# A change to a kernel

A Trainium2 kernel in raw Bass. Each change is traced through the code before it is run; then its result is given, and at the end why.

## The inputs

From the reference program:

~~~python
D_MODEL = 1024
BATCH = 1
SEQ = 512
DEPTH = 2
CTX_LEN = 256
GRID_W = 64
MIX_W = D_MODEL
FOURIER_W = MIX_W // 4
FOURIER_GROUPS = 4
FOURIER_GD = FOURIER_W // FOURIER_GROUPS
POOL_W = MIX_W // 4
POOL_WINDOWS = (2, 4, 8, 16)
POOL_GD = POOL_W // len(POOL_WINDOWS)
ATTN_W = MIX_W - FOURIER_W - POOL_W
QK_DIM = 64
V_DIM = 2 * QK_DIM
N_HEADS = ATTN_W // V_DIM
QK_W = N_HEADS * 2 * QK_DIM
Q_BLOCK = 128
ROPE_THETA = 10000.0
EPS = 1e-6
A_OFF = 0
B_OFF = A_OFF + FOURIER_W
Q_OFF = B_OFF + POOL_W
K_OFF = Q_OFF + QK_W
V_OFF = K_OFF + QK_W
G_OFF = V_OFF + ATTN_W
IN_W = G_OFF + MIX_W
HEAD_DIM = 128
RET_HEADS = D_MODEL // (2 * HEAD_DIM)
RET_DK = HEAD_DIM
RET_DV = HEAD_DIM
HGRN_HEADS = D_MODEL // (2 * HEAD_DIM)
HGRN_DK = HEAD_DIM
HGRN_DV = HEAD_DIM
RET_WIDTH = RET_HEADS * RET_DV
HGRN_WIDTH = HGRN_HEADS * HGRN_DV
MIX_WIDTH = RET_WIDTH + HGRN_WIDTH
RET_QK_W = RET_HEADS * RET_DK
HGRN_QK_W = HGRN_HEADS * HGRN_DK
IN_COLS = sum(SPLIT_SIZES)
D_FF = 2816
def setup_inputs(seed=0):
    out = dict(first_inputs(seed))
    for name, value in second_inputs(seed + 1).items():
        if name != "x":
            out[name + "_2"] = value
    return out
def setup_inputs(seed=0):
    import zlib
    import numpy as np
    out = dict(_drawn_inputs(seed))
    spreads = {}
    factors = {'norm_g': 3.99,
     'qk_norm_g': 8.0,
     'lam_vecs': 4.487,
     'subln_g': 7.383,
     'ret_norm_w_2': 26.189,
     'hgrn_norm_w_2': 27.146,
     'hgrn_lb_logits_2': 8.0,
     'norm1_w_2': 6.784,
     'norm2_w_2': 7.677,
     'ada_b_2': 3.791,
     'conv_b_2': 47.022,
     'final_norm_w_2': 7.33}
    for name, (base, spread) in spreads.items():
        noise = np.random.default_rng([zlib.crc32(name.encode()), seed]).standard_normal(out[name].shape)
        drawn = base * np.exp(spread * noise) if base else spread * noise
        out[name] = jnp.asarray(drawn.astype(out[name].dtype))
    for name, factor in factors.items():
        out[name] = (out[name] * factor).astype(out[name].dtype)
    return out
~~~

## The kernel

This version passes the check below. Parts that the changes do not touch are left out, as marked.

~~~python
import math
from collections import namedtuple
import numpy as np
import concourse.bass as bass
from concourse import mybir
F32 = mybir.dt.float32
F32R = mybir.dt.float32r
BF16 = mybir.dt.bfloat16
I32 = mybir.dt.int32
ALU = mybir.AluOpType
ACT = mybir.ActivationFunctionType
AX = mybir.AxisListType.X
P = 128
D = 1024
KT = D // P
TX = 512
TC = 256
TA = TX + TC
EPS = 1e-6
GRID_W = 64
QK = 64
HEADS = 4
FF = 2816
FFH = FF // P // 2
BLOCK = 32
LEVELS = (1, 2, 4, 8, 16, 32, 64)
# ... lines 27 to 33 left out
X_, C_ = slice(0, TX), slice(TX, TA)
HALVES = (slice(0, QK), slice(QK, P))
LENGTHS = (((0, TX), (TX, TC)), ((0, TX),))
# ... lines 37 to 46 left out
    at, places = 0, {}
# ... lines 48 to 52 left out
def lay_out(inputs):
# ... lines 54 to 62 left out
    for which, name in enumerate(("w_pool", "w_fourier")):
        for l in range(2):
            for g in range(4):
                half = HALVES[g % 2]
                blocks[half, l, which, g // 2, half] = a[name][l, g]
    laid["group_weights"] = blocks
    first = a["w_mod"][0][:, 0:2 * D].reshape(KT, P, 2, MOD_SLOTS, MOD_ROWS * P)
# ... lines 70 to 74 left out
FX, FC = TX // 2 + 1, TC // 2 + 1
def tables():
# ... lines 77 to 87 left out
    out = {"squares": np.stack([t[k] for k in square], 1)}
    f4 = np.float32
    rows = TX // GRID_W
    row = np.repeat(np.arange(rows), GRID_W).astype(f4)
# ... lines 92 to 106 left out
    out["dft_ctx"] = dft(TC)
# ... lines 108 to 121 left out
    at = np.arange(P)
# ... lines 123 to 143 left out
SIGNALS = """
# ... lines 145 to 150 left out
    mod_landed0 mod_landed1 mod_done
    vector_step scalar_step
    eps_set conditions_ready lam_dots lam_exp lam_ready
    first_mod_product first_mod_copied first_mod_turned norm_gain_ready
    squares_summed last_squared norm_summed norm_rooted norm_inverted norm_spread normed h_high h_low_v
    f_fold f_folded f_paired f_turned f_copied f_mixed f_moved f_product f_evened f_stored
# ... lines 157 to 163 stand in the diff
    bound_max bound_exp bounds_ready layer_vectors_ready
    r_rotated r_turned r_keys_in r_scored r_decayed r_state r_state_in r_combined r_stored
    g_key g_grown g_scored g_taken g_spread
    g_near g_near_in g_far_grown g_keys_turned g_keys_in g_state g_state_in g_combined
    conv_linear conv_silu ffn_low
    early_squared early_high early_low early_summed early_spent early_scaled bias_product bias_reduced bias_summed bias_ready early_moved
# ... lines 170 to 178 left out
def unit(l, h, q):
    return l * HEADS * QUERIES[0] + h * QUERIES[l] + q
class Kernel:
    def __init__(self, nc, dram):
        self.nc, self.dram = nc, dram
        self.sem = Signals(*(nc.alloc_semaphore(name) for name in SIGNALS))
# ... lines 185 to 192 left out
        self.col, self.columns = VECTOR_PLACES
# ... lines 194 to 198 left out
    def place(self, name, shape, dt=F32, at=None):
        size = 4
        for n in shape[1:]:
            size *= n
        t = self.nc.alloc_sbuf_tensor_at(name, shape, dt, offset=self.top if at is None else at)
        if at is None:
            self.top += (size + 31) // 32 * 32
        return t
    def place_shared(self):
        self.top = 16640
        self.xT = self.place("xT", [P, KT, TA])
        self.squares = self.place("squares", [P, 5, P])
        self.ident, self.ones, self.ones_half, self.dft_c, self.dft_ns = (self.squares[:, k, :] for k in range(5))
# ... lines 212 to 219 left out
        self.lower = self.top
        self.ps = self.nc.alloc_psum_tensor("ps", [P, 8, 512], F32)
    def place_first(self):
# ... lines 223 to 227 left out
        raw = self.top
# ... lines 229 to 234 left out
        room = self.top
        self.proj = self.place("proj", [P, 18, TA])
        self.proj_r = self.place("proj_rounded", [P, 18, TA], F32R, at=room)
# ... lines 238 to 242 left out
        scratch = self.top
        self.a_q = [self.place(f"a_q{m}", [P, TA], F32R) for m in (0, 1)]
        self.a_khi = [self.place(f"a_khi{m}", [P, TA], F32R) for m in (0, 1)]
# ... lines 246 to 248 left out
        self.mod_chunks = [self.place(f"first_mod{c}", [P, KT, MOD_COLS], at=at)
                           for c, at in enumerate((room, room + chunk, room + 2 * chunk, scratch + 3 * 3072))]
# ... lines 251 to 253 left out
        self.square = self.place("square", [P, TA], at=scratch + 6 * 3072)
        self.dft_x = self.place("dft_x", [P, 2, 2, FX], at=scratch)
        self.f_pair = self.place("f_paired", [P, 2, TA], at=scratch + 8192)
        self.f_edge = self.place("f_edge", [P, 2, 2, 2], at=scratch + 8192 + 6144)
        self.dft_ctx = self.place("dft_ctx", [P, 2, 1, FC], at=scratch + 16384)
        self.f_tok = self.place("f_tok", [P, TA // P, 2, P], at=scratch + 20480)
# ... lines 260 to 266 stand in the diff
        self.mod_places = [self.place_mods("in", room + 16 * 3072, 1, self.conditions),
                           self.place_mods("out", low + 40960, 1, self.conditions)]
        stats = self.place("attention_stats", [P, 176])
        self.k_roots, self.q_scales = stats[:, 0:12], stats[:, 12:108].rearrange("p (h s n) -> p h s n", h=HEADS, s=2)
        self.first_sums = stats[:, 108:132].rearrange("p (h n) -> p h n", h=HEADS)
        self.a_st = stats[:, 132:148].rearrange("p (b n) -> p b n", b=2)
        self.head_roots, self.head_eps = stats[:, 148:160], stats[:, 160:172]
        self.q_roots = self.roots[:, 0:12]
        assert self.top <= 229344, self.top
    def place_second(self):
        self.top = self.lower
        ring = []
        for kind, dt in (("raw", F32), ("hi", F32R), ("lo", F32R)):
            at = self.top
# ... lines 281 to 289 left out
        self.top += 8192 - 2080 - 2048 - 2 * 1536
        self.masks = self.place("level_masks", [P, TC], I32, at=16640 + 4 * TX)
        base = self.top
# ... lines 293 to 296 left out
        gates = self.top
# ... lines 298 to 305 left out
        assert self.top <= 229344, self.top
        self.mixed = [self.place(f"mixed_{n}", [P, KT, TX], F32R, at=base + 16384 * j) for j, n in enumerate(("hi", "lo"))]
# ... lines 308 to 323 left out
        self.first_early_squares = [self.place(f"first_early_square{j}", [P, TX], at=127840 + 3072 * at)
                                    for j, at in enumerate((13, 15))]
# ... lines 326 to 328 left out
        for tag, at in (("mixer", gates), ("ffn", gates + 16384)):
# ... lines 330 to 335 left out
    def modulation(self, l, first, n=1):
# ... lines 337 to 339 left out
    def column(self, name, k=0, n=1):
        return self.cols[:, self.col[name] + k:self.col[name] + k + n]
    def weight_tile(self, name, l, n, first=0, k=KT):
        return self.dram[name][l].rearrange("(k p) n -> p k n", p=P)[:, first:first + k, n * P:(n + 1) * P]
    def weight_slab(self, l, n):
        rows = self.dram["w_in_2"][l].rearrange("(k p) n -> p k n", p=P)
        j, first = n % 4, (n - n % 4) * P
        return rows[:, 2 * j:2 * j + 2, first:first + HEADS * P]
    def plan_tiles(self):
        self.tiles, self.stage_tiles, s = [], {}, self.sem
        only_x = lambda j: [(j, 0, TX)]
        rows = lambda pair: [[x[:, q, :] for q in range(x.shape[1])] for x in pair]
        h, h2, mixed2, act = rows((self.h_hi, self.h_lo)), rows(self.h2), rows(self.mixed), rows((self.act_hi, self.act_lo))
        mixed = [[self.proj_r[:, at[n], :] for n in range(KT)] for at in (GATE_AT, VALUE_AT)]
# ... lines 354 to 357 left out
        for l in (0, 1):
            bank = 1
            for n in (*range(TILE_Q), *heads, *range(TILE_G, TILE_G + KT)):
                parts = []
                for first, count in LENGTHS[0 if TILE_K <= n < TILE_G else l]:
                    bank = 1 - bank
                    parts.append(((7, 2)[bank] if l == 0 and n == 1 else bank, first, count))
                add(("in", l), n, KT, 0, self.weight_tile("w_in", l, n), h, parts, "v" if n >= TILE_G else "a")
            for n in range(8):
                parts = [((1 if l else 2) * (n % 2) + p, *cut) for p, cut in enumerate(LENGTHS[l])]
                add(("out", l), n, KT, 0, self.weight_tile("w_out", l, n), mixed, parts, "v")
        for l in (0, 1):
            heads = [tile + r for r in range(HEADS) for tile in (RQ, RK)]
            for i, n in enumerate((*range(HF, HI), *range(HQ, HF), *range(HI, HG), *range(RV, RG), *heads, *range(RG, HQ),
                                   *range(HG, 32))):
                if n in SLABS:
                    parts = [(bank, 0, HEADS * P) for bank in SLAB_BANKS] if n % 4 == 3 else []
# ... lines 375 to 380 left out
            for half in (0, 1):
                for i in range(FFH):
                    for j, name in enumerate(("w_gate_2", "w_val_2")):
# ... lines 384 to 389 left out
        for u, t in enumerate(self.tiles):
            done, read, free = [], [], []
            for p, (bank, _, _) in enumerate(t.parts):
# ... lines 393 to 399 left out
                free.append(occupant.get(bank))
                occupant[bank] = read[-1]
# ... lines 402 to 407 left out
        for u, t in enumerate(self.tiles):
# ... lines 409 to 433 left out
        first, skips = {"in2": (0, (10, 20)), "out2": (1, ()), "ffn": (0, (20, 21))}[stage[0]]
# ... lines 435 to 440 left out
        done, turns, landed, last = 0, {}, [0, 0], {}
# ... lines 442 to 483 left out
def settle_vector(k, instruction):
    instruction.then_inc(k.sem.vector_step, 1)
    k.vector_steps += 1
    k.nc.vector.wait_ge(k.sem.vector_step, k.vector_steps)
# ... lines 488 to 491 left out
    rows = 2 if is_slab(t) else t.k
    sync.dma_start(k.buffers[u][0].rearrange("p (k n) -> p k n", k=rows), t.source).then_inc(k.landed[u][0], 16)
def round_tile(k, u):
# ... lines 495 to 498 left out
    k.nc.scalar.activation(hi, raw, ACT.Copy).then_inc(k.sem.weight_rounded, 1)
# ... lines 500 to 507 left out
        last = k.nc.tensor.matmul(out[b:b + BLOCK, :], values[:, b:b + BLOCK], ones, start=start, stop=stop)
    return last
def multiply_rows(k, u, p, rows, ready=None, after=None, spent=None):
    t, tensor = k.tiles[u], k.nc.tensor
    _, hi, lo = k.buffers[u]
    bank, first, count = t.parts[p]
# ... lines 514 to 518 left out
        cut = slice(q * P, (q + 1) * P)
# ... lines 520 to 530 left out
def multiply_part(k, u, p, ready=None, after=None):
    t, tensor = k.tiles[u], k.nc.tensor
    _, hi, lo = k.buffers[u]
    bank, first, count = t.parts[p]
# ... lines 535 to 572 left out
    for row in (0, 1):
# ... lines 574 to 580 left out
    for row in (0, 1):
# ... lines 582 to 593 left out
def linear_sync(k, stage, first=0):
# ... lines 595 to 626 left out
    rows, biases = early(call)
# ... lines 628 to 647 left out
        last = tensor.matmul(k.ps[:, 2, 4 + n:5 + n], bias_places(k, call)[1][:, n, :], k.ones[:, 0:1], start=True, stop=True)
# ... lines 649 to 653 left out
def early_row_scalar(k, call, stage, n):
    s, scalar, (rows, _), (gain, _) = k.sem, k.nc.scalar, early(call), early_segment(k, call)
# ... lines 656 to 660 left out
    scalar.activation(early_token_rows(k, call)[0][n][:, :], x, ACT.Copy, scale=gain[:, n:n + 1]).then_inc(s.early_high, 1)
def early_add_vector(k, call, n):
    s, vector, rows = k.sem, k.nc.vector, early(call)[0]
# ... lines 664 to 668 left out
    s, vector, rows, (gain, _) = k.sem, k.nc.vector, early(call)[0], early_segment(k, call)
# ... lines 670 to 675 left out
    at, products = early(call)[1] + n, bias_places(k, call)[0][n % 2]
# ... lines 677 to 680 left out
        cut = slice(q * P, (q + 1) * P)
        last = scalar.activation(products[:, cut], k.buffers[u][0][:, cut], ACT.Copy, scale=shift[:, q:q + 1])
# ... lines 683 to 686 left out
    places, sums = bias_places(k, call)
# ... lines 688 to 691 left out
def early_norm_scalar(k, call, stage):
    s, scalar, (rows, biases), (_, shift) = k.sem, k.nc.scalar, early(call), early_segment(k, call)
# ... lines 694 to 714 left out
    scalar.activation(k.ssq[:, X_], spread_roots(k, TX), ACT.Copy).then_inc(s.early_moved, 1)
    scalar.wait_ge(s.bias_summed, biases // 3 + 1)
    scalar.activation(k.early_bias, k.ps[:, 2, 4:7], ACT.Copy).then_inc(s.bias_ready, 1)
    round_tile(k, own[5])
def early_norm_vector(k, call):
    s, vector, (rows, biases), (gain, shift) = k.sem, k.nc.vector, early(call), early_segment(k, call)
# ... lines 721 to 769 left out
    own, first = k.stage_tiles[stage], 0 if call is None else 3
# ... lines 771 to 824 left out
def scalar_load_condition(k, place, v, done=0):
# ... lines 826 to 831 left out
        row = k.mod_places[place][0][:, v, :]
        k.nc.scalar.activation(row, row, ACT.Silu).then_inc(k.sem.condition_ready, 1)
def add_squares(k, x, cut, square, n, apart=True):
# ... lines 835 to 859 left out
    sums = [part[:, q:q + 1] for part in norm_sums(k, call) for q in range(part.shape[1])]
# ... lines 861 to 876 left out
        last = tensor.transpose(spread_roots(k, t)[:, q * P:(q + 1) * P], over, k.ident)
# ... lines 878 to 886 left out
    at = 0
    for part in norm_sums(k, call):
        n = part.shape[1]
        last = scalar.activation(k.roots[:, at:at + n], part, ACT.Sqrt, bias=k.eps[:, 0:1], scale=1.0 / D)
# ... lines 891 to 899 left out
        for first, count, gain, _ in segments:
# ... lines 901 to 904 left out
        for n, (first, count, _, shift) in enumerate(segments):
# ... lines 906 to 911 left out
        rows = range(MOD_ROWS * j, MOD_ROWS * (j + 1))
# ... lines 913 to 932 left out
        for n, (first, count, _, shift) in enumerate(segments):
# ... lines 934 to 944 left out
        last = sum_features(k, k.ps[:, 4 + q, 0:1], squares[:, q * P:(q + 1) * P], k.ones[:, 0:1], start, stop)
# ... lines 946 to 950 left out
        last = tensor.transpose(k.ps[:, 4, q * P:(q + 1) * P], k.roots[:, q:q + 1].broadcast_to([P, P]), k.ident)
# ... lines 952 to 971 left out
    x, (bank, _, count) = k.xT[:, KT - 1, C_], k.tiles[u].parts[1]
# ... lines 973 to 1015 left out
        at = 2 * (step - CONTEXT_ROWS[0])
# ... lines 1017 to 1026 left out
        at = 2 * (step - CONTEXT_ROWS[0])
# ... lines 1028 to 1049 left out
def scored_at(l, s):
    for h in range(HEADS):
        for j in range(QUERIES[l]):
            if score_step(l, h, j) == s:
                return [(h, j)]
    return []
# ... lines 1056 to 1066 left out
def place_of(k, i, cut=slice(0, TA)):
    return k.proj[:, i, cut]
def key_place(k, h, cut=slice(0, TA)):
    return k.proj[:, 4 + 3 * h, cut]
def query_place(k, h, cut=slice(0, TA)):
# ... lines 1072 to 1074 left out
def first_tensor(k, l, ready):
# ... lines 1076 to 1085 left out
    for i, u in enumerate(k.stage_tiles["in", l]):
        if i < 2:
            continue
        both = len(k.tiles[u].parts) == 2
# ... lines 1090 to 1096 left out
def first_products(k, l, s):
# ... lines 1098 to 1107 left out
    for h, j in scored_at(l, s):
# ... lines 1109 to 1119 left out
def fourier_tensor(k, l, s):
    n, tensor = k.sem, k.nc.tensor
    if s == 3:
        tensor.wait_ge(n.group_weights_landed, 16)
        for g in range(2):
            for c, m in enumerate((k.dft_c, k.dft_ns)):
# ... lines 1126 to 1143 left out
    if s in (16, 17):
# ... lines 1145 to 1148 left out
        last.then_inc(n.f_product, 1)
    if l == 0 and s in (18, 19):
# ... lines 1151 to 1153 left out
        for c in range(2):
            last = tensor.matmul(k.ps[:, (4, 2)[g], c * TC:c * TC + FC], k.f_tok[:, 4 + c, g, :], k.dft_ctx[:, c, 0, :],
                                 start=True, stop=True)
        last.then_inc(n.f_mixed, 1)
    if l == 0 and s in (20, 21):
# ... lines 1159 to 1161 left out
        for c in range(2):
            last = tensor.matmul(k.ps[:, (6, 4)[g], c * TC:c * TC + FC], k.f_cw[:, g, c, :], f_context_freq(k, g, c),
                                 start=True, stop=True)
        last.then_inc(n.f_product, 1)
# ... lines 1166 to 1171 left out
    n, tensor, (first, length, g) = k.sem, k.nc.tensor, pool_parts(l)[m]
# ... lines 1173 to 1182 left out
    n, tensor, at, own = k.sem, k.nc.tensor, HEADS * l + h, k.stage_tiles["in", l]
# ... lines 1184 to 1212 left out
def keys_of(j):
    return (0, TA) if j < TX // P else (TX, TC)
def score_view(k, count):
    return k.banks(2, 2 * TA).rearrange("p (m n) -> p m n", m=2)[:, :, 0:count]
def score_tensor(k, l, h, j):
    n, tensor, at = k.sem, k.nc.tensor, unit(l, h, j)
    first, count = keys_of(j)
    cut = slice(j * P, (j + 1) * P)
    if j == 0:
        head = HEADS * l + h + 1
        tensor.wait_ge(n.a_prepared_a, 4 * head)
        tensor.wait_ge(n.a_prepared_v, 6 * head - 2)
        tensor.wait_ge(n.a_prepared_g, 2 * head)
    if j == 2:
        tensor.wait_ge(n.a_prepared_v, 6 * (HEADS * l + h + 1))
    if h == j == 0:
# ... lines 1229 to 1242 stand in the diff
        at, (first, count) = unit(l, h, j), keys_of(j)
        tensor.wait_ge(n.p_moved, at + 1)
        if at:
            tensor.wait_ge(n.head_stored, 2 * at - 1)
        if j == 0:
            tensor.wait_ge(n.v_copied, 2 * (HEADS * l + h) + 2)
# ... lines 1249 to 1252 left out
        last.then_inc(n.headed, 1)
    for h, j in scored_at(l, s - 4):
        at, (first, count) = unit(l, h, j), keys_of(j)
        tensor.wait_ge(n.p_combined, at + 1)
        if h == j == 0:
            tensor.wait_ge(n.pool_stored, 4 * l + 2 * parts_of(l))
        for c in range(count // P):
            if at and c == TX // P:
                tensor.wait_ge(n.head_stored, 2 * at - 1)
            last = tensor.transpose(k.banks(5, count)[:, c * P:(c + 1) * P], k.a_p[at % 2][0][:, c * P:(c + 1) * P], k.ident)
        last.then_inc(n.p_turned, 1)
# ... lines 1264 to 1278 left out
def turn_first_head(k, l, h, p, bank):
    n, tensor, (first, count) = k.sem, k.nc.tensor, LENGTHS[l][p]
# ... lines 1281 to 1283 left out
    elif bank == 7:
        tensor.wait_ge(n.head_gated, head_part(l, h, 0 if h == HEADS - 1 else p))
    for c in range(count // P):
        cut = slice(first + c * P, first + (c + 1) * P)
        last = tensor.transpose(k.ps[:, bank, c * P:(c + 1) * P], query_place(k, h, cut), k.ident)
# ... lines 1289 to 1321 left out
def first_evacuate(k, l, i, p):
    n, scalar, u = k.sem, k.nc.scalar, k.stage_tiles["in", l][i]
    t = k.tiles[u]
    bank, first, count = t.parts[p]
    product, cut = k.ps[:, bank, 0:count], slice(first, first + count)
    scalar.wait_ge(*k.part_done[u][p])
    if i < 4:
        scalar.activation(place_of(k, i, cut), product, ACT.Copy).then_inc(n.evacuated_a, 1)
    elif i >= 16:
        if p == 0:
            if GATE_AT[i - 16] < 16:
                scalar.wait_ge(n.headed, unit(l, (GATE_AT[i - 16] - 4) // 3, QUERIES[l] - 1) + 1)
# ... lines 1334 to 1336 left out
    else:
        h, kind = divmod(i - 4, 3)
        at = HEADS * l + h
        if kind == 2:
            scalar.activation(place_of(k, i, cut), product, ACT.Copy).then_inc(n.evacuated_a, 1)
        else:
# ... lines 1343 to 1348 left out
            scalar.activation(place_of(k, i, cut), product, ACT.Copy,
                              scale=k.column("qk_norm_g", 2 * l + 1 - kind)).then_inc(n.evacuated_a, 1)
def fourier_scalar(k, l, s):
    n, scalar = k.sem, k.nc.scalar
    if s == 5:
        scalar.wait_ge(n.f_fold, l + 1)
        scalar.activation(k.f_cw[:, :, :, :].rearrange("p g s n -> p (g s n)"), k.ps[:, 3, :], ACT.Copy).then_inc(
            n.f_folded, 1)
    if s in TURN_STEPS:
        g = TURN_STEPS.index(s)
        scalar.wait_ge(n.f_turned, 2 * l + g + 1)
        scalar.activation(k.f_tok[:, 0:SPAN[l] // P, g, :], k.banks(5 - 2 * g, SPAN[l]).rearrange("p (q n) -> p q n", n=P),
                          ACT.Copy).then_inc(n.f_copied, 1)
    if 11 <= s < 15:
# ... lines 1363 to 1368 left out
        else:
            last = scalar.activation(freq, product, ACT.Copy)
        last.then_inc(n.f_moved, 1)
    if s in (16, 17):
        g = s - 16
        scalar.wait_ge(n.f_product, 4 * l + g + 1)
        scalar.activation(f_even(k, g), k.ps[:, F_BANKS[g][0], 0:FX], ACT.Copy).then_inc(n.f_evened, 1)
    if l == 0 and s in (18, 19):
# ... lines 1377 to 1382 left out
        scalar.activation(f_context_freq(k, g, 1), product[:, TC:TC + FC], ACT.Copy).then_inc(n.f_moved, 1)
    if l == 0 and s in (20, 21):
        g = s - 20
        scalar.wait_ge(n.f_product, 2 + g + 1)
        scalar.activation(f_context_even(k, g), k.ps[:, (6, 4)[g], 0:FC], ACT.Copy).then_inc(n.f_evened, 1)
def fourier_vector(k, l, s):
# ... lines 1389 to 1393 left out
    if l == 0 and s in (21, 22):
        g = s - 21
        unfold_frequencies(k, f_context_even(k, g), k.ps[:, (6, 4)[g], TC:TC + FC], place_of(k, g, C_), 2 + g + 1)
PAIR_STEPS = (5, 8)
def pair_tokens(k, l, g):
    n, vector = k.sem, k.nc.vector
    vector.wait_ge(*k.evacuated[k.stage_tiles["in", l][g]])
    at = 0
    for p, (first, length) in enumerate(LENGTHS[l]):
        a, half = place_of(k, g, slice(first, first + length)), length // 2
# ... lines 1404 to 1417 left out
def pool_scalar(k, l, m):
    if m >= 2 * parts_of(l):
        return
    n, scalar, (first, length, g) = k.sem, k.nc.scalar, pool_parts(l)[m]
    scalar.wait_ge(n.pool_product, 4 * l + m + 1)
    scalar.activation(place_of(k, 2 + g, slice(first, first + length)), k.ps[:, POOL_BANKS[m], 0:length], ACT.Copy,
                      scale=k.column("pool_scale", 2 * l + g)).then_inc(n.pool_stored, 1)
def rope_scalar(k, l, h, r):
    n, scalar, at = k.sem, k.nc.scalar, HEADS * l + h
    if r == 1:
        scalar.wait_ge(n.qk_inverted, 2 * at + 1)
        scalar.activation(k.head_sq[0][:, :].rearrange("p (a o) -> p a o", o=QK),
                          k.k_roots.rearrange("p (a o) -> p a o", o=1).broadcast_to([P, 2 * TA // P, QK]),
                          ACT.Copy).then_inc(n.k_widened, 1)
    if r in (8, 10):
        j = (8, 10).index(r)
        scalar.wait_ge(n.v_turned, 2 * at + j + 1)
        scalar.activation(value_blocks(k, h)[:, 4 * j:4 + 2 * j, :],
                          k.ps[:, 7, 0:(4, 2)[j] * P].rearrange("p (c n) -> p c n", n=P), ACT.Copy).then_inc(n.v_copied, 1)
# ... lines 1437 to 1441 left out
    n, at = k.sem, HEADS * l + h
# ... lines 1443 to 1446 left out
def prepare_scalar(k, l, h, r):
    n, scalar, at = k.sem, k.nc.scalar, HEADS * l + h
    if r == 0:
        scalar.wait_ge(n.k_scaled, 2 * at + 2)
        if h:
            scalar.wait_ge(n.scored, unit(l, h, 0))
        else:
            scalar.wait_ge(n.f_stored, 4 * l + 2 * parts_of(l))
        for m in (0, 1):
            scalar.activation(k.a_khi[m][HALVES[1 - m], :], key_place(k, h)[HALVES[m], :], ACT.Copy).then_inc(
                n.a_prepared_a, 1)
    if r == 1:
        scalar.wait_ge(n.qk_roped, 2 * at + 2)
# ... lines 1460 to 1485 stand in the diff
        at = unit(l, h, j)
        scalar.wait_ge(n.headed, at + 1)
        out = k.ps[:, 6, 2 * P:3 * P]
        scalar.activation(query_place(k, h, slice(j * P, (j + 1) * P)), out, ACT.Copy).then_inc(n.head_stored, 1)
    for h, j in scored_at(l, s - 4):
        at, (first, count) = unit(l, h, j), keys_of(j)
        scalar.wait_ge(n.p_turned, at + 1)
        if at:
# ... lines 1494 to 1501 stand in the diff
        if at >= 2:
            scalar.wait_ge(n.p_turned, at - 1)
        st = k.a_st[:, at % 2, :]
        for m in (0, 1):
            total = st[:, 4:5] if m else k.first_sums[:, h, j:j + 1]
            scalar.activation(k.a_p[at % 2][m][:, 0:count], score_view(k, count)[:, m, :], ACT.Exp, bias=st[:, 2 + m:3 + m],
                              scale=k.q_scales[:, h, 0, 2 * j + m:2 * j + m + 1], accum_out=total).then_inc(n.exped, 1)
    for h, j in scored_at(l, s - VALUE_LAG[l]):
        at = unit(l, h, j)
        scalar.wait_ge(n.head_stored, 2 * at + 1)
        scalar.activation(k.ssq[:, TX:TX + P], query_place(k, h, slice(j * P, (j + 1) * P)), ACT.Square,
                          accum_out=head_sums(k, h, j, 1)).then_inc(n.head_stored, 1)
# ... lines 1514 to 1519 left out
def round_row(k, l, row):
# ... lines 1521 to 1525 left out
    scalar.activation(k.proj_r[:, GATE_AT[row], 0:t], k.proj[:, VALUE_AT[row], 0:t], ACT.Copy).then_inc(n.row_high, 1)
def first_vector(k, l):
    own = k.stage_tiles["in", l]
    k.nc.vector.wait_ge(k.sem.rope_landed, 16)
    for s in range(STEPS):
# ... lines 1531 to 1535 left out
        if l:
            context_vector(k, s)
        for h, j in scored_at(l, s - 2):
            combine_vector(k, l, h, j)
        h, r = head_at(s, 21, 12)
        if r in (0, 3, 5, 7):
# ... lines 1542 to 1549 stand in the diff
        if s in POOL_STEPS:
            pool_vector(k, l, POOL_STEPS.index(s))
        h, r = head_at(s, 21, 12)
        if r in (1, 4, 8):
            rope_vector(k, l, h, r)
        norm_heads_vector(k, l, s)
# ... lines 1556 to 1569 left out
def gate_vector(k, l, i, p):
    n, vector, u = k.sem, k.nc.vector, k.stage_tiles["in", l][i]
    bank, first, count = k.tiles[u].parts[p]
    vector.wait_ge(n.gate_curved, KT * parts_of(0) * l + parts_of(l) * (i - 16) + p + 1)
    place = place_of(k, GATE_AT[i - 16], slice(first, first + count))
    vector.scalar_tensor_tensor(place, place, 1.0, k.ps[:, bank, 0:count], ALU.add, ALU.mult).then_inc(n.evacuated_v, 1)
GATE_STEPS = (69, 72, 77, 81)
POOL_STEPS = (13, 17, 19, 22)
def pool_vector(k, l, m):
# ... lines 1579 to 1581 left out
    first, length, g = pool_parts(l)[m]
    cut, edge = slice(first, first + length), 16
    low, high, whole = slice(0, 64), slice(64, P), slice(0, P)
# ... lines 1585 to 1589 left out
    if g == 0:
        for at in (0, edge + length):
            settle_vector(k, vector.memset(pad[:, 0, at:at + edge], 0.0))
    settle_vector(k, vector.tensor_copy(pad[:, 0, edge:edge + length], place_of(k, 2 + g, cut)))
    sums = [(1, 0, -1, 0, 7, whole), (2, 1, -1, 1, 6, high if g == 0 else whole)]
    if g == 1:
        sums += [(1, 2, -2, 2, 4, whole), (2, 1, -4, 4, 0, high)]
    for dst, src, d0, d1, reach, rows in sums:
        a, b = edge - reach, edge + length + reach
        settle_vector(k, vector.tensor_tensor(pad[rows, dst, a:b], pad[rows, src, a + d0:b + d0], pad[rows, src, a + d1:b + d1],
                                              ALU.add))
    for rows, src in ((low, 1), (high, 2)):
# ... lines 1602 to 1605 left out
        settle_vector(k, vector.tensor_tensor(blocks(mean[rows, g, cut]), blocks(pad[rows, src, edge:edge + length]), counts,
                                              ALU.mult))
        last = vector.tensor_tensor(mean[rows, g, cut], mean[rows, g, cut], pad[rows, 0, edge:edge + length], ALU.subtract)
        if src == 1:
            settle_vector(k, last)
    last.then_inc(n.pool_mean, 1)
def rope_vector(k, l, h, r):
    n, vector, at = k.sem, k.nc.vector, HEADS * l + h
# ... lines 1614 to 1623 left out
    if r in (1, 4):
        j = (1, 4).index(r)
        place, sines = (key_place, query_place)[j](k, h, X_), k.ssq[:, X_]
# ... lines 1627 to 1629 left out
        settle_vector(k, vector.stream_shuffle(sines, place, ROTATED))
        vector.tensor_tensor(sines, sines, k.rope[:, 1, :], ALU.mult)
        settle_vector(k, vector.tensor_tensor(place, place, k.rope[:, 0, :], ALU.mult))
        vector.tensor_tensor(place, place, sines, ALU.add).then_inc(n.qk_roped, 1)
    if r in (3, 5):
        j = (3, 5).index(r)
        first, count = LENGTHS[0][j]
        place = key_place(k, h, slice(first, first + count))
# ... lines 1638 to 1640 left out
def prepare_vector(k, l, h, r):
    n, vector, at, t = k.sem, k.nc.vector, HEADS * l + h, SPAN[l]
    if r == 0:
        vector.wait_ge(n.k_scaled, 2 * at + 2)
        if h:
            vector.wait_ge(n.scored, unit(l, h, 0))
        else:
            vector.wait_ge(n.f_stored, 4 * l + 2 * parts_of(l))
        for m in (0, 1):
            own = HALVES[m]
            vector.tensor_copy(k.a_khi[m][own, :], key_place(k, h)[own, :]).then_inc(n.a_prepared_v, 1)
    if r == 1:
        vector.wait_ge(n.a_prepared_a, 4 * at + 2)
        for m in (0, 1):
            own = HALVES[m]
            vector.wait_ge(n.a_prepared_v, 6 * at + m + 1)
            vector.tensor_tensor(k.proj_r[own, 4 + 3 * h, :], key_place(k, h)[own, :], k.a_khi[m][own, :].bitcast(F32),
                                 ALU.subtract).then_inc(n.a_prepared_g, 1)
    if r in (1, 3):
        cut = (slice(0, 2 * P), slice(2 * P, t))[(1, 3).index(r)]
        vector.wait_ge(n.qk_roped, 2 * at + 2)
        for m in (0, 1):
            own, other = HALVES[m], HALVES[1 - m]
            vector.wait_ge(n.a_prepared_a, 4 * at + 2 + m + 1)
            vector.tensor_tensor(k.a_q[m][other, cut], query_place(k, h)[own, cut], k.a_q[m][own, cut].bitcast(F32),
                                 ALU.subtract).then_inc(n.a_prepared_v, 1)
def maxima_vector(k, l, h, j):
    n, vector, at = k.sem, k.nc.vector, unit(l, h, j)
    st = k.a_st[:, at % 2, :]
    vector.wait_ge(n.scored, at + 1)
    if at >= 2:
        vector.wait_ge(n.exped, 2 * at - 2)
    settle_vector(k, vector.tensor_reduce(st[:, 0:2], score_view(k, keys_of(j)[1]), AX, ALU.max))
    vector.tensor_tensor(st[:, 2:4], st[:, 0:2], k.q_scales[:, h, 1, 2 * j:2 * j + 2], ALU.mult).then_inc(n.biased, 1)
def combine_vector(k, l, h, j):
    n, vector, at = k.sem, k.nc.vector, unit(l, h, j)
    count = keys_of(j)[1]
    st, (p0, p1) = k.a_st[:, at % 2, :], k.a_p[at % 2]
    vector.wait_ge(n.exped, 2 * at + 2)
    settle_vector(k, vector.reciprocal(st[:, 5:6], st[:, 4:5]))
    settle_vector(k, vector.scalar_tensor_tensor(st[:, 6:7], k.first_sums[:, h, j:j + 1], k.small[:, l:l + 1], st[:, 5:6],
                                                 ALU.mult, ALU.mult))
    vector.scalar_tensor_tensor(p0[:, 0:count], p1[:, 0:count], st[:, 6:7], p0[:, 0:count], ALU.mult, ALU.add).then_inc(
        n.p_combined, 1)
def norm_heads_vector(k, l, s):
    for g, heads in enumerate(HEAD_GROUPS):
# ... lines 1687 to 1691 left out
def vary_first_heads(k, l, heads):
    n, vector, blocks = k.sem, k.nc.vector, SPAN[l] // P
    vector.wait_ge(n.head_stored, 2 * unit(l, heads[-1], QUERIES[l] - 1) + 2)
    for h in heads:
        totals, at = k.first_sums[:, h, 0:blocks], 6 * (h % 2)
        settle_vector(k, vector.scalar_tensor_tensor(k.head_eps[:, at:at + blocks], totals, EPS, totals, ALU.mult, ALU.mult))
        last = vector.scalar_tensor_tensor(k.head_roots[:, at:at + blocks], head_sums(k, h, 0, blocks), 1.0 / P,
                                           k.head_eps[:, at:at + blocks], ALU.mult, ALU.add)
    last.then_inc(n.head_varied, 1)
def scale_first_head(k, l, h):
    n, vector, blocks = k.sem, k.nc.vector, SPAN[l] // P
    vector.wait_ge(n.head_inverted, first_groups(l) + group_of(h) + 1)
    value = query_place(k, h, slice(0, SPAN[l])).rearrange("p (c n) -> p c n", n=P)
    roots = k.head_roots[:, 6 * (h % 2):6 * (h % 2) + blocks].rearrange("p (c o) -> p c o", o=1).broadcast_to([P, blocks, P])
    vector.tensor_tensor(value, value, roots, ALU.mult).then_inc(n.head_scaled, 1)
def gate_first_head(k, l, h, p, bank):
    n, vector, u, (first, count) = k.sem, k.nc.vector, k.stage_tiles["in", l][20 + h], LENGTHS[l][p]
    vector.wait_ge(n.head_turned, head_part(l, h, p) + 1)
    vector.wait_ge(*k.part_read[u][p])
    cut = slice(first, first + count)
# ... lines 1712 to 1738 left out
def rest_of_row(k, l, row):
    n, vector, t = k.sem, k.nc.vector, SPAN[l]
    vector.wait_ge(n.row_high, KT * l + row + 1)
    vector.tensor_tensor(k.proj_r[:, VALUE_AT[row], 0:t], k.proj[:, VALUE_AT[row], 0:t],
                         k.proj_r[:, GATE_AT[row], 0:t].bitcast(F32), ALU.subtract).then_inc(n.row_low, 1)
# ... lines 1744 to 1812 left out
def start_sync(k):
# ... lines 1814 to 1816 left out
        rows = slice(2 * part, 2 * part + 2)
        sync.dma_start(k.xT[:, rows, :], dram["tokens"][:, rows, :]).then_inc(landed, 16)
    sync.dma_start(k.squares[:, :, :], dram["squares"]).then_inc(s.consts_landed, 16)
# ... lines 1820 to 1833 left out
        rows = slice(half * KT // 2, (half + 1) * KT // 2)
# ... lines 1835 to 1840 left out
        last = sum_features(k, norm_sums(k, 0)[0][:, q:q + 1], k.ssq[:, q * P:(q + 1) * P], k.ones[:, 0:1])
# ... lines 1842 to 1846 left out
        last = tensor.transpose(spread_roots(k, TA)[:, q * P:(q + 1) * P], over, k.ident)
# ... lines 1848 to 1878 left out
        last = k.nc.tensor.transpose(turned_condition(k, v)[:, q * P:(q + 1) * P],
                                     k.act_c[:, q, v:v + 1].broadcast_to([P, P]), k.ident)
# ... lines 1881 to 1904 left out
        last = sum_features(k, first_mod_columns(k, j)[:, 2 * b:2 * b + 2], k.first_mod_rows[j][:, b * P:(b + 1) * P],
                            versions(k))
# ... lines 1907 to 1910 left out
    s, vector, first = k.sem, k.nc.vector, MOD_ROWS * j
# ... lines 1912 to 1920 left out
def start_scalar(k):
# ... lines 1922 to 1924 left out
    scalar.activation(k.act_c[:, :, 0:2], k.column("c", 0, 16).rearrange("p (v q) -> p q v", v=2), ACT.Silu).then_inc(
# ... lines 1926 to 1932 left out
def copy_condition(k, v):
    s, scalar = k.sem, k.nc.scalar
    scalar.wait_ge(s.condition_turned, v + 1)
    scalar.activation(k.conditions[:, v, :], turned_condition(k, v), ACT.Copy).then_inc(s.condition_ready, 1)
def copy_first_mod(k, j):
    s, scalar = k.sem, k.nc.scalar
    scalar.wait_ge(s.first_mod_product, j + 1)
    scalar.activation(k.first_mod_rows[j][:, :], first_mod_product(k, j), ACT.Copy).then_inc(s.first_mod_copied, 1)
# ... lines 1941 to 1977 left out
        last = vector.scalar_tensor_tensor(k.small[:, l:l + 1], k.small[:, 2 * l + 3:2 * l + 4], -init,
                                           k.small[:, 2 * l + 2:2 * l + 3], ALU.add, ALU.subtract)
# ... lines 1980 to 1983 left out
def first_norm_gain(k, l, first, n):
    s, vector = k.sem, k.nc.vector
    for v in range(2):
        vector.scalar_tensor_tensor(k.norm_gain[:, l, v, first:first + n], k.mod1[:, l, v, 8 + first:8 + first + n], 1.0,
                                    k.column("norm_g", 8 * l + first, n), ALU.add, ALU.mult).then_inc(s.norm_gain_ready, 1)
# ... lines 1989 to 2040 left out
def layer_vectors(k, l, j):
    s, vector = k.sem, k.nc.vector
    vector.wait_ge(s.mod_done, k.chunks_done[((("in", 1), ("in2", 0)), (("ffn", 0, 1), ("in2", 1)))[l][j]])
    vector.scalar_tensor_tensor(k.gains2[:, 8 * j:8 * j + 8], k.modulation(l, (SC1, SC2)[j], 8), 1.0,
                                k.column(("norm1_w_2", "norm2_w_2")[j], 8 * l, 8), ALU.add, ALU.mult).then_inc(
# ... lines 2046 to 2138 left out
def mixer_tensor_end(k, l, i):
    s, tensor, at = k.sem, k.nc.tensor, HEADS * l
    if 9 <= i < 16:
        j = i - 9
        half, bank = LEVELS[j], level_bank(j)
        tensor.wait_ge(s.g_grown, 8 * l + j + 1)
        tensor.wait_ge(s.g_taken, 8 * l + max(1, j))
        for c in range(16):
# ... lines 2147 to 2151 left out
            for b in range(0, P, 2 * wide):
                keys = slice(c * P + b, c * P + b + BLOCK)
# ... lines 2154 to 2244 left out
def mixer_evacuate(k, l, i):
    s, scalar, u = k.sem, k.nc.scalar, k.stage_tiles["in2", l][i]
    t, at = k.tiles[u], HEADS * l
    if is_slab(t):
        for b, (bank, _, _) in enumerate(t.parts):
# ... lines 2250 to 2252 left out
            scalar.activation(to, values, ACT.Copy).then_inc(s.evacuated_a, 1)
# ... lines 2254 to 2273 left out
def mixer_scalar_products(k, l, i):
# ... lines 2275 to 2282 left out
    if i == 17:
        scalar.wait_ge(s.g_near, l + 1)
        scalar.activation(k.near[:, :], k.banks(4, 1024), ACT.Copy).then_inc(s.g_near_in, 1)
    if i == 18:
        scalar.wait_ge(s.g_keys_turned, l + 1)
        scalar.activation(far_keys(k), k.banks(2, 1024), ACT.Copy).then_inc(s.g_keys_in, 1)
# ... lines 2289 to 2299 left out
    if i == 18:
        scalar.wait_ge(s.g_state, l + 1)
        scalar.activation(k.f[:, 2 * TX:3 * TX], k.ps[:, 4, :], ACT.Copy).then_inc(s.g_state_in, 1)
    h, r = retention_step(i - 1)
    if r == 1:
        scalar.wait_ge(s.r_combined, at + h + 1)
        scalar.activation(k.r_out[:, h, :], k.ps[:, 7, :], ACT.Copy, scale=k.decay[:, h, P + 1:P + 2]).then_inc(s.r_stored, 1)
# ... lines 2307 to 2330 left out
def round_head(k, l, n):
    s, scalar = k.sem, k.nc.scalar
    scalar.wait_ge(s.m_gated, 8 * l + GATE_ORDER.index(n) + 1)
    scalar.activation(k.mixed[0][:, head_row(n), :], head_value(k, n), ACT.Copy).then_inc(s.m_high, 1)
# ... lines 2335 to 2398 left out
def grow_level(k, l, j):
    s, vector, half = k.sem, k.nc.vector, LEVELS[j]
    f, keys, queries = (x[:, :].rearrange("p (b t) -> p b t", t=2 * half) for x in (k.f, k.key, k.g_q))
# ... lines 2402 to 2431 left out
def grow_far(k, l):
    s, vector = k.sem, k.nc.vector
    f, keys, queries = (x[:, :].rearrange("p (b t) -> p b t", t=2 * P) for x in (k.f, k.key, k.g_q))
# ... lines 2435 to 2438 left out
    vector.tensor_tensor(keys[:, :, 0:P], keys[:, :, 0:P], f[:, :, 2 * P - 1:].broadcast_to(shape), ALU.mult).then_inc(
# ... lines 2440 to 2490 left out
def ffn_scalar(k, l, half):
    s, scalar = k.sem, k.nc.scalar
    own = k.stage_tiles["ffn", l, half]
    def evacuate(u):
# ... lines 2495 to 2497 left out
        if u % 2 == 0:
# ... lines 2499 to 2501 left out
            scalar.activation(k.conv[:, :], product, ACT.Identity, bias=k.column("conv_b_2", 22 * l + half * FFH + i),
                              scale=k.column("conv_w_2", 66 * l + 44 + half * FFH + i)).then_inc(s.conv_linear, 1)
# ... lines 2504 to 2651 left out
~~~

## The check

Each version is built for the chip and then run in the instruction-level simulator with its race detector on. The run must end, and the outputs must be finite and agree with the reference within bounds. A version can fail by a data race, a semaphore race, a deadlock, NaN or inf, wrong values, a read of memory that it has not written, or a refusal by the build. The simulator fills memory that was never written with NaN and refuses most reads of bytes that still belong to an earlier tile.

## Change 1, to the kernel above

~~~diff
--- before.py
+++ after.py
@@ -157,7 +157,7 @@
     pool_mean pool_product pool_stored
     qk_summed qk_meant qk_inverted k_widened k_spread k_scaled qk_roped v_turned v_copied
     gate_curved
-    a_prepared_a a_prepared_v a_prepared_g a_cleared a_padded scored biased exped p_combined p_turned p_moved headed head_stored
+    a_prepared_a a_prepared_v a_prepared_g scored biased exped p_combined p_turned p_moved headed head_stored
     head_varied head_inverted head_scaled head_turned head_gated
     row_gated row_high row_low
     m_squared m_meant m_inverted m_scaled m_turned m_gated m_high head_low
@@ -260,7 +260,6 @@
         self.lam_products = self.place("lam_products", [P, 2, 2, QK], at=self.top)
         self.head_sq = [self.place(f"head_sq{j}", [P, TA]) for j in (0, 1)]
         self.conditions = self.place("conditions", [P, 2, D])
-        self.a_qz = self.place("a_query_padded", [P, 2, 2, P], F32R, at=self.top)
         self.lamv = self.place("lamv", [P, 2, 4, QK], at=self.top)
         self.lamv = self.place("lamv", [P, 2, 4, QK], at=self.top)
         self.f_cw = self.place("f_cw", [P, 2, 2, P])
@@ -1229,14 +1228,19 @@
         tensor.wait_ge(n.pool_stored, 4 * l + 2 * parts_of(l))
     else:
         tensor.wait_ge(n.exped, 2 * at)
-    tensor.wait_ge(n.a_padded, 2 * at + 2)
-    for m, bank, column, b, w in SCORE_PIECES[j >= TX // P]:
-        out, keys = k.ps[:, bank, column:column + w], slice(first + b, first + b + w)
-        tensor.matmul(out, k.a_q[m][:, cut], k.a_khi[m][:, keys], start=True, stop=False)
-        last = tensor.matmul(out, k.a_qz[:, at % 2, m, :], k.proj_r[:, 4 + 3 * h, keys], start=False, stop=True)
+    for m, bank, column, b, w, opens in SCORE_PIECES[j >= TX // P]:
+        tensor.matmul(k.ps[:, bank, column:column + w], k.a_q[m][:, cut], k.a_khi[m][:, first + b:first + b + w],
+                      start=opens, stop=False)
+    for m, bank, column, b, closes in LOW_PIECES[j >= TX // P]:
+        rows = HALVES[m]
+        last = tensor.matmul(k.ps[:, bank, column:column + TC], k.a_q[m][rows, cut],
+                             k.proj_r[rows, 4 + 3 * h, first + b:first + b + TC], start=False, stop=closes)
     last.then_inc(n.scored, 1)
-SCORE_PIECES = (((0, 2, 0, 0, TX), (1, 4, 0, TC, TX), (0, 3, 0, TX, TC), (1, 3, TC, 0, TC)),
-                ((0, 2, 0, 0, TC), (1, 3, TC, 0, TC)))
+SCORE_PIECES = (((0, 2, 0, 0, TX, True), (1, 4, 0, TC, TX, True), (0, 3, 0, TX, TC, True), (1, 3, TC, 0, TC, False)),
+                ((0, 2, 0, 0, TC, True), (1, 3, TC, 0, TC, True)))
+LOW_PIECES = (((0, 2, 0, 0, False), (1, 3, TC, 0, False), (0, 2, TC, TC, True), (1, 4, 0, TC, False),
+               (0, 3, 0, TX, True), (1, 4, TC, TX, True)),
+              ((0, 2, 0, 0, True), (1, 3, TC, 0, True)))
 def attention_tensor(k, l, s):
     n, tensor = k.sem, k.nc.tensor
     for h, j in scored_at(l, s - VALUE_LAG[l]):
@@ -1460,26 +1464,6 @@
         for m in (0, 1):
             scalar.activation(k.a_q[m][HALVES[m], 0:SPAN[l]], query_place(k, h)[HALVES[m], 0:SPAN[l]], ACT.Copy).then_inc(
                 n.a_prepared_a, 1)
-def pad_scalar(k, l, h, j):
-    n, scalar, at = k.sem, k.nc.scalar, unit(l, h, j)
-    if h == j == 0:
-        scalar.wait_ge(n.a_cleared, l + 1)
-    if j == 0:
-        scalar.wait_ge(n.a_prepared_a, 4 * (HEADS * l + h + 1))
-    if j >= 2 or h and at >= 2:
-        scalar.wait_ge(n.scored, at - 1)
-    for m in (0, 1):
-        scalar.activation(k.a_qz[HALVES[m], at % 2, m, :], k.a_q[m][HALVES[m], j * P:(j + 1) * P], ACT.Copy).then_inc(
-            n.a_padded, 1)
-def clear_padding(k, l):
-    n, vector = k.sem, k.nc.vector
-    vector.wait_ge(n.f_product, (4, 6)[l])
-    for m in (0, 1):
-        other = HALVES[1 - m]
-        last = vector.tensor_scalar(k.a_qz[other, :, m, :], k.squares[other, 0:2, :], 0.0, None, ALU.mult)
-        if m == 0:
-            settle_vector(k, last)
-    last.then_inc(n.a_cleared, 1)
 def attention_scalar(k, l, s):
     n, scalar = k.sem, k.nc.scalar
     for h, j in scored_at(l, s - VALUE_LAG[l]):
@@ -1494,8 +1478,6 @@
             scalar.wait_ge(n.headed, at)
         scalar.activation(k.a_pt[:, first // P:(first + count) // P, :],
                           k.banks(5, count).rearrange("p (c n) -> p c n", n=P), ACT.Copy).then_inc(n.p_moved, 1)
-    for h, j in scored_at(l, s + 2):
-        pad_scalar(k, l, h, j)
     for h, j in scored_at(l, s - 1):
         at, (first, count) = unit(l, h, j), keys_of(j)
         scalar.wait_ge(n.biased, at + 1)
@@ -1542,8 +1524,6 @@
             rope_vector(k, l, h, r)
         for h, j in scored_at(l, s):
             maxima_vector(k, l, h, j)
-        if s == 25:
-            clear_padding(k, l)
         if s in (13, 17):
             split_tile(k, own[i + 1])
         fourier_vector(k, l, s)
~~~

### Trace

1. The diff, in order.
 - `SIGNALS` loses `a_cleared` and `a_padded`.
 - `place_first` loses `a_qz`, [P,2,2,128] F32R, placed at `self.top` without moving it.
 - `score_tensor` loses `wait_ge(n.a_padded, 2*at+2)`. The second product becomes a 64-row one from `a_q[m][rows]` and `proj_r[rows, 4+3h]`. `start` now comes from `opens`, `stop` from `closes`; banks 2, 3 and 4 are written.
 - `SCORE_PIECES` gains a field and `LOW_PIECES` is new.
 - `pad_scalar` and `clear_padding` go, with both calls.

2. Are the operands of the low product the same values as before? `pad_scalar` copied `a_q[m][HALVES[m], j*P:(j+1)*P]` into the own half of `a_qz`, and `clear_padding` zeroed the other half. The old product over 128 rows was therefore q_high · k_low on the own half plus zero times the rest. The new product contracts only `HALVES[m]`: rows 0:64 for m=0 and 64:128 for m=1. `a_q[m][HALVES[m]]` is the high query from `prepare_scalar`, and `proj_r[own, 4+3h]` is key minus `a_khi`. The wide product still gives (q_high + q_low)·k_high, because `a_khi[m]` carries the same keys in both halves. The sum is unchanged.

3. Does the geometry cover every score? `score_view` puts m=0 at flat columns 0:768 from bank 2, and m=1 at 768:1536. For j<4, `first`=0 and count=768.
 - m=0: bank 2 columns 0:512 hold keys 0:512; bank 3 columns 0:256 hold keys 512:768. Low pieces (2,0,b 0), (2,256,b 256), (3,0,b 512) match.
 - m=1: bank 3 columns 256:512 hold keys 0:256; bank 4 columns 0:512 hold keys 256:768. Low pieces (3,256,b 0), (4,0,b 256), (4,256,b 512) match.
 - j=4 and 5: `first`=512, count=256. Bank 2 columns 0:256 and bank 3 columns 256:512, with low pieces at the same places. `score_view(k, 256)` reads exactly those.
 All six low pieces have width TC=256 and none crosses a bank.

4. Do the written bits survive? Before, each start was followed at once by its own accumulation. Now the low products come after all wide ones, so a second start in bank 3 would clear the bits of m=0. For j<4 the bank 3 order is (0,3,0,…,True), then (1,3,TC,…,False). The first clears the whole bank's bits and sets those of columns 0:256. The second finds columns 256:512 clear and overwrites, as the Trainium skill's PSUM page describes. Low products with `start=False` find every bit set and add. Banks 2 and 4 have one start each over 512 columns. For j≥4 banks 2 and 3 each hold one group, so both may say True. A stale bit from the previous unit is removed by that same first start.

5. Is each bank closed? Bank 2: `False`, then `True` at the third piece. Bank 3: `False` at the second piece, `True` at the fifth. Bank 4: `False`, then `True` last. For j≥4 each closes once. No piece follows a close in its bank.

6. Low products use rows 0:64 and rows 64:128, which are different row tiles. Can two of them hit one bank at once? The PSUM page says different row tiles must not write one bank together and that software must see to it. Number the pieces 1 to 6: (rows 0, bank 2), (64, 3), (0, 2), (64, 4), (0, 3), (64, 4). Neighbours 1-2, 2-3, 3-4, 4-5 and 5-6 are always in different banks. The one cross-tile pair in a bank is 2 and 5. Piece 5 needs the rows that 3 uses, and 3 follows 1. All have 256 moving columns, so 1 and 2 stream together, then 3 and 4, then 5 and 6. Piece 2 has streamed by the time 5 begins. No semaphore orders them, so a detector that demands one would object; the page's matmul order of start and end, together with the piece between them, is what holds them apart.

7. Boundary with the wide products: the last wide one uses all 128 rows, so it shares rows with each low product and cannot run beside one. For j≥4 the pair is (0,2),(1,3): different banks. The next unit's wide products wait for `exped` at 2·at, which follows `scored`.

8. Operand legality: starts 0 and 64 with 64 rows match allowed row positions. Stationary and moving operands have the same start partition, both F32R, and the output is all 128 partitions of PSUM.

9. What did `a_padded` order that must now be ordered otherwise?
 - High queries: `wait_ge(n.a_prepared_a, 4*head)` at j==0 covers all four scalar steps of the head.
 - Low queries: `a_prepared_v` at 6·head−2 covers columns 0:256 (j=0,1), and 6·head at j==2 covers the rest.
 - Low keys: `a_prepared_g` 2·head.
 For unit 0 these are 4, 4 and 2; for h=3 of layer 0, 16, 22 and 8. All waits remain.

10. Overwrites of `a_q` and `a_khi` by the next head: `prepare_scalar` and `prepare_vector` at r==0 wait for `scored` ≥ unit(l,h,0), all units of the earlier heads. `scored` sits on the last low matmul, and the TensorE page says matmuls complete in program order even across tiles, so one increment covers the m=0 tile too.

11. Did the dropped `f_product` wait on VectorE protect anything else? It guarded `a_qz` against `f_cw`, which begins at the same `self.top`. With `a_qz` gone, no write of it lands on `f_cw` any more. Reuse of the Fourier scratch by `a_khi` waits for `f_stored` 4 (layer 0) or 6 (layer 1), which follows `f_evened` and `f_product`. The scores' first use of banks 2 to 4 is behind `pool_stored`, and behind `a_prepared_v`, itself issued after the `f_stored` wait.

12. Scalar's dropped `scored` wait: its Exp writes still wait for `biased`, and VectorE raises that only after `scored`. The overwrite of the query place waits for `headed`, later than `scored` of the same unit. No remaining printed line waits on `a_padded` or `a_cleared`, so there is no stuck wait. `self.top` did not move, so space is unchanged.

13. No certain fault was found. The riskiest access is piece 5, rows 0:64 into bank 3, after piece 2 from rows 64:128 in that bank; it is kept apart by `(0, 2, TC, TC, True)` between them on the same rows. The next risk, clearing of bits in bank 3, is closed by `(1, 3, TC, 0, TC, False)`. The forecast is that the version passes, with a bank conflict between row tiles as the residual risk.

Verdict before the run: it passes the check (chance of passing: 77 in 100).

### Result

The version failed with a data race.

~~~text
PsumBankConflict: PSUM bank conflict (core 0): PE WRITE(ps) and the earlier PE WRITE(ps) both use PSUM bank 3, partitions 0-31, and nothing orders them: the earlier instruction is PE instruction #632 and engine PE is only synchronized with PE instructions through #594. PSUM collision: two Tensor Engine matmuls from different row tiles (stationary operands at SBUF partitions 64 and 0, tiling mode 64x128) write the same PSUM bank quadrant (partitions 0-127 and 0-127) without ordering. The PE array runs different row tiles of one tiling mode concurrently; on trn2 this is NRT error 1004 (PSUM_COLLISION) at 4 or more fp32 columns per matmul and silently wrong sums at 1-2 columns.
Prior Instruction I-1965 :  PE Matmult out=[dt.float32@ps_set+1792:[[4096, 128], [1, 256]]] in=[dt.float32r@proj_rounded_77_set+887808:[[13824, 64], [1, 256]], dt.float32r@a_q1_83_set+49152:[[768, 64], [1, 128]]] start_tensor_calc=False stop_tensor_calc=False tile_size=(64, 128) tile_position=(64, 0) 
Current Instruction I-1968 :  PE Matmult out=[dt.float32@ps_set+1536:[[4096, 128], [1, 256]]] in=[dt.float32r@proj_rounded_77_set+3584:[[13824, 64], [1, 256]], dt.float32r@a_q0_82_set:[[768, 64], [1, 128]]] start_tensor_calc=False stop_tensor_calc=True tile_size=(64, 128) tile_position=(0, 0) 
~~~

## Trying a fix

Step 6 found it: its pieces 2 and 5 are I-1965 (rows 64, `ps` column 1792) and I-1968 (rows 0, column 1536), both in bank 3. PE is synchronized only through #594, before #632. Piece 5 needs a completion wait on piece 2.

~~~diff
--- before.py
+++ after.py
@@ -158,5 +158,5 @@
     qk_summed qk_meant qk_inverted k_widened k_spread k_scaled qk_roped v_turned v_copied
     gate_curved
-    a_prepared_a a_prepared_v a_prepared_g scored biased exped p_combined p_turned p_moved headed head_stored
+    a_prepared_a a_prepared_v a_prepared_g low_crossed scored biased exped p_combined p_turned p_moved headed head_stored
     head_varied head_inverted head_scaled head_turned head_gated
     row_gated row_high row_low
@@ -1234,6 +1234,10 @@
     for m, bank, column, b, closes in LOW_PIECES[j >= TX // P]:
         rows = HALVES[m]
+        if bank == 3 and m == 0:
+            tensor.wait_ge(n.low_crossed, TX // P * (HEADS * l + h) + j + 1)
         last = tensor.matmul(k.ps[:, bank, column:column + TC], k.a_q[m][rows, cut],
                              k.proj_r[rows, 4 + 3 * h, first + b:first + b + TC], start=False, stop=closes)
+        if bank == 3 and not closes:
+            last.then_inc(n.low_crossed, 1)
     last.then_inc(n.scored, 1)
 SCORE_PIECES = (((0, 2, 0, 0, TX, True), (1, 4, 0, TC, TX, True), (0, 3, 0, TX, TC, True), (1, 3, TC, 0, TC, False)),
~~~

Piece 2 raises `low_crossed` when it completes, and piece 5 waits for it. Only units with j below 4 raise it, four per head in either layer, so the count is 4*(HEADS*l+h)+j+1. The raising product is never the one that carries `scored`. One signal is added where the change removed two. Banks 2 and 4 hold one row tile each, and `exped` separates units. The remaining risk is a hidden fault at the start of layer 1. Chance of passing: 88 in 100.

The patched version passed the check.

The run confirms that a completion wait on piece 2 clears the check; the patched version was not run on a chip. The patch cures the fault at the only bank that both row tiles of the low products write, and gives up any overlap of pieces 2 and 5. In the forecast, "`exped` separates units" is false where `h == j == 0`: that unit waits for `pool_stored` instead.

## Why change 1 failed

The rule comes from the message and from the Trainium skill's PSUM page: two matmuls from different row tiles of one tiling mode may not write the same PSUM bank, in the same quadrant of partitions, unless software orders them. Before the change, `k.a_qz[:, at % 2, m, :]` used all 128 rows for both halves, so these products had no two row tiles to keep apart. Chip: not run; the PSUM page names the hazard.

The trace in hindsight. Step 6 went wrong. It picked out the exact pair, "The one cross-tile pair in a bank is 2 and 5", and admitted "No semaphore orders them", then closed the suspicion with an argument from streaming times. It took equal widths of 256 columns and the piece between them for an ordering. The TensorE page states program-order start and end, yet also shows matmuls of different row tiles running together about 4 ns apart, so that order does not keep their writes apart. The loop over `LOW_PIECES` held no wait or increment between pieces; the patched version adds both for bank 3.

Step 13 carried this into a pass while naming the right residual risk. Two other steps say too much for the start of layer 1, though the failure does not come from them. Step 7 has every next unit wait for `exped`, but the unit with `h == j == 0` waits for `pool_stored`. Step 10 has every next head's overwrites wait for `scored`, but for `h == 0` both prepare functions wait for `f_stored` instead. The recounts of steps 3, 4, 5 and 9 hold.

To carry over. When full-row products are split into half-row ones, list for each PSUM bank and quadrant of partitions the row tiles that write it. Where two different row tiles of one tiling mode write the same one, move one to another bank or put a completion wait or an explicit drain between them; half-row matmuls that stand between them on the queue, as here, do not supply that order.
